# A change to a kernel

A Trainium2 kernel in Tile. Each change is traced through the code before it is run; then its result is given, and at the end why.

## The inputs

From the reference program:

~~~python
D_MODEL = 1024
BATCH = 1
SEQ = 256
DEPTH = 4
N_MIXERS = 3
MEM_LEN = 256
EPS = 1e-6
DA_HEADS = 8
DA_QK_DIM = 64
DA_V_DIM = 2 * DA_QK_DIM
Q_BLOCK = 128
REL_BUCKETS = 32
REL_MAX_DIST = 128
HG_EXPAND = 128
HG_HEADS = D_MODEL // HG_EXPAND
HG_V_DIM = D_MODEL // HG_HEADS
HG_CHUNK = 64
SG_CHUNK = 128
SG_GROUPS = 8
SG_WIDTH = D_MODEL
SG_GROUP_DIM = SG_WIDTH // SG_GROUPS
CA_HEADS = 4
CA_HEAD_DIM = D_MODEL // CA_HEADS
D_FF = int(math.ceil(8 * D_MODEL / 3 / 256)) * 256
N_A = (DEPTH + 2) // 3
N_B = (DEPTH + 1) // 3
N_C = DEPTH // 3
kernel_name = "hybrid_diffattn_hgrn2_gmlp_trunk"
_drawn_inputs = setup_inputs
def setup_inputs(seed: int = 0) -> dict:
    key = jax.random.key(seed)
    k = jax.random.split(key, 32)
    f32 = jnp.float32
    def nrm(kk, shape, scale):
        return jax.random.normal(kk, shape, f32) * scale
    def gain(kk, shape):
        return 1.0 + nrm(kk, shape, 0.02)
    D = D_MODEL
    return {
        "x": nrm(k[0], (BATCH, SEQ, D), 1.0),
        "mem": nrm(k[1], (BATCH, MEM_LEN, D), 1.0),
        "rel_bias": nrm(k[2], (DA_HEADS, REL_BUCKETS), 0.5),
        "norm_mix": gain(k[3], (DEPTH, D)),
        "norm_cross": gain(k[4], (DEPTH, D)),
        "norm_ffn": gain(k[5], (DEPTH, D)),
        "norm_mem": gain(k[6], (D,)),
        "norm_final": gain(k[7], (D,)),
        "da_w_in": nrm(k[8], (N_A, D, 3 * D), D ** -0.5),
        "da_w_out": nrm(k[9], (N_A, D, D), D ** -0.5),
        "da_lq1": nrm(k[10], (N_A, DA_QK_DIM), 0.1),
        "da_lk1": nrm(k[11], (N_A, DA_QK_DIM), 0.1),
        "da_lq2": nrm(k[12], (N_A, DA_QK_DIM), 0.1),
        "da_lk2": nrm(k[13], (N_A, DA_QK_DIM), 0.1),
        "da_subln": gain(k[14], (N_A, DA_V_DIM)),
        "hg_w_in": nrm(k[15], (N_B, D, 4 * D), D ** -0.5),
        "hg_w_out": nrm(k[16], (N_B, D, D), D ** -0.5),
        "hg_lower_bounds": nrm(k[17], (DEPTH, HG_HEADS * HG_EXPAND), 0.5),
        "hg_onorm": gain(k[18], (N_B, HG_V_DIM)),
        "sg_w_in": nrm(k[19], (N_C, D, 2 * SG_WIDTH), D ** -0.5),
        "sg_w_out": nrm(k[20], (N_C, SG_WIDTH, D), SG_WIDTH ** -0.5),
        "sg_vnorm": gain(k[21], (N_C, SG_WIDTH)),
        "sg_w_s": nrm(k[22], (N_C, SG_GROUPS, SG_CHUNK, SG_CHUNK), SG_CHUNK ** -0.5),
        "sg_b_s": 1.0 + nrm(k[23], (N_C, SG_GROUPS, SG_CHUNK), 0.1),
        "ca_w_q": nrm(k[24], (DEPTH, D, D), D ** -0.5),
        "ca_w_kv": nrm(k[25], (DEPTH, D, 2 * D), D ** -0.5),
        "ca_w_o": nrm(k[26], (DEPTH, D, D), D ** -0.5),
        "ffn_w_gu": nrm(k[27], (DEPTH, D, 2 * D_FF), D ** -0.5),
        "ffn_w_down": nrm(k[28], (DEPTH, D_FF, D), D_FF ** -0.5),
    }
def setup_inputs(seed=0):
    import zlib
    import numpy as np
    out = dict(_drawn_inputs(seed))
    spreads = {}
    factors = {'norm_cross': 8.0,
     'norm_mem': 8.0,
     'norm_final': 2.861,
     'da_subln': 2.945,
     'hg_lower_bounds': 4.333,
     'hg_onorm': 6.032,
     'sg_vnorm': 8.0}
    for name, (base, spread) in spreads.items():
        noise = np.random.default_rng([zlib.crc32(name.encode()), seed]).standard_normal(out[name].shape)
        drawn = base * np.exp(spread * noise) if base else spread * noise
        out[name] = __import__('jax').numpy.asarray(drawn.astype(out[name].dtype))
    for name, factor in factors.items():
        out[name] = (out[name] * factor).astype(out[name].dtype)
    return out
~~~

## The kernel

This version passes the check below. Parts that the changes do not touch are left out, as marked.

~~~python
import math
from contextlib import ExitStack
import numpy as np
import concourse.bass as bass
import concourse.tile as tile
from concourse import mybir
from concourse._compat import with_exitstack
F32 = mybir.dt.float32
F32R = mybir.dt.float32r
U8 = mybir.dt.uint8
AF = mybir.ActivationFunctionType
ALU = mybir.AluOpType
AX = mybir.AxisListType
P = 128
D = 1024
S = 256
DEPTH = 4
# ... lines 18 to 21 left out
N_RAW, N_SPL = 3, 3
# ... lines 23 to 33 left out
    runs, lo = [], 0
# ... lines 35 to 39 left out
def level_masks():
# ... lines 41 to 43 left out
    for e in range(7):
        half = 1 << e
        out.append((s // (2 * half) == t // (2 * half)) & ((s // half) % 2 == 0) & ((t // half) % 2 == 1))
    return np.ascontiguousarray(np.stack(out, 1).astype(np.float32))
class Trunk:
    def __init__(self, ctx, tc, a, out):
        self.tc, self.nc, self.a, self.out = tc, tc.nc, a, out
        pool = lambda name, **kw: ctx.enter_context(tc.tile_pool(name=name, **kw))
        self.pc = pool("const", bufs=1)
# ... lines 53 to 60 stand in the diff
        self.plan = []
    def slab(self, i, shape, dt=F32, name=None):
        return self.pslab.tile(shape, dt, tag=f"S{i}", name=name)
    def small(self, shape, name, dt=F32, bufs=None):
        return self.psm.tile(shape, dt, name=name, tag=name, bufs=bufs)
    def ps(self, name="ps"):
        return self.pps.tile([P, 512], F32, tag="ps", name=name)
    def plan_block(self, w, cols, nk):
        self.plan.append(len(self.units))
        for u in range(nk // 2):
            self.units.append((w, cols, u))
    def load_to(self, n):
        nc = self.nc
        while self.n_load < min(n, len(self.units)):
            w, cols, u = self.units[self.n_load]
            width = sum(c for _, c in cols)
            r = self.pw.tile([P, 2, width], F32, tag="raw", bufs=N_RAW, name="wraw")
            o = 0
            for c0, cw in cols:
                nc.sync.dma_start(
                    out=r[:, :, o : o + cw],
                    in_=w[u * 256 : (u + 1) * 256, c0 : c0 + cw].rearrange("(k p) n -> p k n", p=P),
                )
                o += cw
            self.raw[self.n_load] = r
            self.n_load += 1
# ... lines 87 to 104 left out
    def block(self, xh, xl, nk, mode, done, width=1024):
# ... lines 106 to 113 left out
        acc = {}
        def mm(key, k, kk, wh, wl, parts):
            first, last = k == 0, k == nk - 1
            if key not in acc:
                acc[key] = self.pacc.tile([P, 512], F32, tag="acc", name="acc")
# ... lines 119 to 159 left out
    def act_split(self, hi, lo, src, g=None):
        nc = self.nc
        if g is None:
            nc.scalar.copy(hi, src)
            nc.vector.tensor_tensor(lo, src, hi.bitcast(F32), op=ALU.subtract)
        else:
            nc.scalar.activation(hi, src, AF.Copy, scale=g)
            nc.vector.scalar_tensor_tensor(lo, src, g, hi.bitcast(F32), op0=ALU.mult, op1=ALU.subtract)
    def transpose_split(self, src, hi, lo, chunks, gain):
        nc = self.nc
        for c in range(0, len(chunks), 2):
            ps = self.ps("pst")
            two = chunks[c : c + 2]
            for i, (cs, _) in enumerate(two):
                for t in range(2):
                    nc.tensor.transpose(
                        ps[:, i * 256 + t * P : i * 256 + (t + 1) * P], src[:, t, cs * P : (cs + 1) * P], self.ident
                    )
            if gain is None:
                c0 = two[0][1]
                n = len(two)
                self.act_split(
# ... lines 182 to 184 left out
            else:
                for i, (_, cd) in enumerate(two):
                    self.act_split(hi[:, cd, :], lo[:, cd, :], ps[:, i * 256 : (i + 1) * 256], gain(cd))
    def power(self, out, ss, n):
        nc = self.nc
        nc.vector.tensor_scalar(out, ss, 1.0 / n, EPS, op0=ALU.mult, op1=ALU.add)
        nc.gpsimd.tensor_tensor(out, out, self.mhalf[:, : out.shape[1]], op=ALU.pow)
    def sumsq(self, acc, src):
        junk = self.small([P, 512], "junk", bufs=1)
# ... lines 194 to 206 stand in the diff
        nc, a, tc = self.nc, self.a, self.tc
# ... lines 208 to 220 stand in the diff
        nc.scalar.dma_start(out=g2[16:18, :], in_=a["da_subln"])
        nc.scalar.dma_start(out=g2[18:19, :], in_=a["hg_onorm"])
        self.ones = self.pc.tile([P, P], F32, name="ones")
# ... lines 224 to 226 left out
        self.masks = self.pc.tile([P, 8, P], U8, name="masks")
        mf = self.slab(7, [P, 8, P], name="masksf")
        nc.scalar.dma_start(out=mf, in_=a["c_masks"])
        nc.gpsimd.tensor_copy(self.masks, mf)
        self.G = self.pc.tile([P, P + 19], F32, name="G")
        ps = self.ps("psg")
        nc.tensor.transpose(ps[:, :P], g1, self.ident)
        nc.tensor.transpose(ps[:, P : P + 19], g2, self.ident[:19, :19])
# ... lines 235 to 244 left out
        m = self.small([P, 8], "lbm", bufs=1)
        nc.vector.tensor_reduce(m, lbr.rearrange("p l c -> p c l"), axis=AX.X, op=ALU.max)
        e = self.small([P, 4, 8], "lbe", bufs=1)
        nc.vector.tensor_tensor(e, lbr, m.unsqueeze(1).to_broadcast([P, 4, 8]), op=ALU.subtract)
        nc.scalar.activation(e, e, AF.Exp)
        z = self.small([P, 8], "lbz", bufs=1)
        nc.vector.tensor_reduce(z, e.rearrange("p l c -> p c l"), axis=AX.X, op=ALU.add)
        nc.vector.reciprocal(z, z)
        sm = self.small([P, 2, 8], "lbs", bufs=1)
        nc.vector.tensor_tensor(sm, e[:, 0:2, :], z.unsqueeze(1).to_broadcast([P, 2, 8]), op=ALU.mult)
        self.lb = self.pc.tile([P, 2, 8], F32, name="lb")
# ... lines 256 to 265 stand in the diff
        nc.vector.tensor_reduce(ls, pr.rearrange("p a l d -> p (a l) d"), axis=AX.X, op=ALU.add)
        nc.scalar.activation(ls, ls, AF.Exp)
        self.lam = self.pc.tile([P, 2], F32, name="lam")
        self.gsub = self.pc.tile([P, 2], F32, name="gsub")
        nc.vector.tensor_tensor(self.lam, ls[:, 0:2], ls[:, 2:4], op=ALU.subtract)
        for j in range(2):
            li = 0.8 - 0.6 * math.exp(-0.3 * (3 * j))
            nc.vector.tensor_scalar_add(self.lam[:, j : j + 1], self.lam[:, j : j + 1], li)
# ... lines 274 to 280 stand in the diff
            nc.gpsimd.tensor_copy(tb[:, 255 - hi : 256 - lo], rel[:, b : b + 1].to_broadcast([8, n]))
        self.tbd = self.pd.tile([8, 384], F32, name="tbd")
# ... lines 283 to 288 stand in the diff
                self.sumsq(ss[:, t, n : n + 1], self.mem[:, t, n * 512 : (n + 1) * 512])
        st = self.small([P, 2], "sst", bufs=2)
        nc.vector.tensor_reduce(st, ss, axis=AX.X, op=ALU.add)
        r = self.small([P, 2], "rstd", bufs=2)
        self.power(r, st, D)
        for t in range(2):
            nc.vector.tensor_scalar_mul(self.mem[:, t], self.mem[:, t], r[:, t : t + 1])
        self.mh = self.slab(0, [P, 8, 256], F32R, name="mh")
        self.ml = self.slab(1, [P, 8, 256], F32R, name="ml")
        self.transpose_split(self.mem, self.mh, self.ml, [(c, c) for c in range(8)], self.g_mem)
    def begin_norm(self, pair, gain):
        self.xh = self.slab(pair, [P, 8, 256], F32R, name="xh")
        self.xl = self.slab(pair + 1, [P, 8, 256], F32R, name="xl")
        self.xss = self.small([P, 2, 2], "ss", bufs=2)
        self.xgain = gain
    def norm_half(self, n):
        for t in range(2):
            self.sumsq(self.xss[:, t, n : n + 1], self.x[:, t, n * 512 : (n + 1) * 512])
        self.transpose_split(self.x, self.xh, self.xl, [(c, c) for c in range(4 * n, 4 * n + 4)], self.xgain)
        if n == 1:
            st = self.small([P, 2], "sst", bufs=2)
            self.nc.vector.tensor_reduce(st, self.xss, axis=AX.X, op=ALU.add)
            self.rstd = self.small([P, 2], "rstd", bufs=2)
            self.power(self.rstd, st, D)
    def into_x(self, pair, gain):
# ... lines 314 to 316 left out
        def done(t, n, ps):
            xs = self.x[:, t, n * 512 : (n + 1) * 512]
            nc.vector.tensor_tensor(xs, ps, xs, op=ALU.add)
            if t == 1:
                if gain is not None:
# ... lines 322 to 325 left out
    def final_half(self, n):
        nc = self.nc
        if n == 0:
            self.xss = self.small([P, 2, 2], "ss", bufs=2)
        for t in range(2):
            self.sumsq(self.xss[:, t, n : n + 1], self.x[:, t, n * 512 : (n + 1) * 512])
        if n == 1:
            st = self.small([P, 2], "sst", bufs=2)
            nc.vector.tensor_reduce(st, self.xss, axis=AX.X, op=ALU.add)
            r = self.small([P, 2], "rstd", bufs=2)
            self.power(r, st, D)
            y = self.slab(9, [P, 2, D], name="y")
            for t in range(2):
                for n in range(2):
                    c = slice(n * 512, (n + 1) * 512)
                    nc.vector.scalar_tensor_tensor(
                        y[:, t, c], self.x[:, t, c], r[:, t : t + 1], self.gfin[:, c], op0=ALU.mult, op1=ALU.mult
                    )
                    nc.sync.dma_start(
                        out=self.out[0].rearrange("(t p) d -> p t d", p=P)[:, t, c], in_=y[:, t, c]
                    )
# ... lines 347 to 366 stand in the diff
        bias = self.slab(12, [P, NH, 256], name="bias")
        if l == 0:
            self.make_bias(bias)
        else:
            nc.scalar.dma_start(out=bias, in_=self.biasd)
        v = self.slab(11, [P, 2, D], name="dv")
        kt = self.slab(10, [P, 8, 256], name="dk")
        qt = self.slab(9, [P, 8, 256], name="dq")
        xh, xl = self.chunks(self.xh), self.chunks(self.xl)
        rstd = self.rstd
        def done_k(b, ps):
            nc.vector.tensor_tensor(
                kt[:, 2 * b : 2 * b + 2, :], ps.rearrange("p (c t) -> p c t", c=2),
                self.rb.unsqueeze(1).to_broadcast([P, 2, 256]), op=ALU.mult,
            )
        def done_q(b, ps):
# ... lines 383 to 443 stand in the diff
        nc = self.nc
# ... lines 445 to 451 stand in the diff
            nc.tensor.matmul(ps, lhsT=flip, rhs=rev[:, h : h + 2, :], start=True, stop=True)
# ... lines 453 to 470 stand in the diff
                    c = slice((hp * 2 + h) * P, (hp * 2 + h + 1) * P)
                    nc.vector.scalar_tensor_tensor(
                        ov[:, h, t, :], pv[:, h, t, :], r[:, i : i + 1], times[:, t, c], op0=ALU.mult, op1=ALU.mult
                    )
        self.transpose_split(o, oh, ol, [(2 * hp, 2 * hp), (2 * hp + 1, 2 * hp + 1)], lambda c: gain)
    def hgrn2(self, l, fill):
        nc = self.nc
        rstd = self.rstd
        xh, xl = self.chunks(self.xh), self.chunks(self.xl)
        q = self.slab(9, [P, 8, 256], name="hq")
        f = self.slab(10, [P, 8, 256], name="hf")
# ... lines 482 to 488 stand in the diff
        def done_g(t, n, ps):
            nc.scalar.activation(g[:, t, n * 512 : (n + 1) * 512], ps, AF.Silu, scale=rstd[:, t : t + 1])
        def done_f(b, ps):
            fs = f[:, 2 * b : 2 * b + 2, :]
            nc.vector.tensor_tensor(
                fs, ps.rearrange("p (c t) -> p c t", c=2), self.rb.unsqueeze(1).to_broadcast([P, 2, 256]), op=ALU.mult
            )
            nc.scalar.activation(fs, fs, AF.Sigmoid)
            for c in (2 * b, 2 * b + 1):
                nc.vector.tensor_scalar(
                    f[:, c, :], f[:, c, :], self.lb[:, 1, c : c + 1], self.lb[:, 0, c : c + 1], op0=ALU.mult, op1=ALU.add
                )
            nc.vector.tensor_scalar(kk[:, 2 * b : 2 * b + 2, :], fs, -1.0, 1.0, op0=ALU.mult, op1=ALU.add)
        def done_q(b, ps):
            qs = q[:, 2 * b : 2 * b + 2, :]
            nc.vector.tensor_tensor(
# ... lines 505 to 556 stand in the diff
            pso = self.ps("pso")
            for i in range(2):
                h = 2 * hp + i
                oo = i * 256
                hv = slice(h * P, (h + 1) * P)
                nc.tensor.matmul(pso[:, oo : oo + P], lhsT=A[:, 0, h, :], rhs=v[:, 0, hv], start=True, stop=True)
                nc.tensor.matmul(pso[:, oo + P : oo + 256], lhsT=A01[:, h, :], rhs=v[:, 0, hv], start=True, stop=False)
                nc.tensor.matmul(pso[:, oo + P : oo + 256], lhsT=A[:, 1, h, :], rhs=v[:, 1, hv], start=False, stop=True)
            if hp == 0:
                oh = self.slab(10, [P, 8, 256], F32R, name="oh")
                ol = self.slab(11, [P, 8, 256], F32R, name="ol")
            self.heads_out(o, pso, hp, oh, ol, self.g_on, g)
        fill()
        self.block(self.chunks(oh), self.chunks(ol), 8, "A", self.into_x(5, self.g_cross(l)))
    def sgu(self, l, fill):
        nc, a = self.nc, self.a
        rstd = self.rstd
        xh, xl = self.chunks(self.xh), self.chunks(self.xl)
        u = self.slab(9, [P, 8, 256], name="su")
        v = self.slab(10, [P, 2, D], name="sv")
# ... lines 577 to 582 left out
        nc.gpsimd.affine_select(
            out=w, in_=w, compare_op=ALU.is_ge, fill=0.0, base=0, pattern=[[0, 8], [-1, P]], channel_multiplier=1
        )
        for hq in range(2):
            ps = self.ps("psw")
            for i in range(4):
                nc.tensor.transpose(ps[:, i * P : (i + 1) * P], w[:, hq * 4 + i, :], self.ident)
            nc.scalar.copy(wT[:, hq * 4 : hq * 4 + 4, :], ps.rearrange("p (g t) -> p g t", g=4))
        ss = self.small([P, 2, 2], "vss", bufs=1)
        def done_v(t, n, ps):
            vs = v[:, t, n * 512 : (n + 1) * 512]
# ... lines 594 to 604 stand in the diff
        rv = self.small([P, 2], "vr", bufs=1)
        self.power(rv, st, D)
# ... lines 607 to 615 stand in the diff
                gi = 2 * gp + i
                for t in range(2):
# ... lines 618 to 621 left out
                nc.vector.scalar_tensor_tensor(
                    y[:, gi, :].rearrange("p (t s) -> p t s", t=2),
                    ps[:, i * 256 : (i + 1) * 256].rearrange("p (t s) -> p t s", t=2),
                    self.g_v(gi),
# ... lines 626 to 660 stand in the diff
            nc.vector.tensor_tensor(mx, mx, nsc, op=ALU.mult)
            for t in range(2):
                nc.scalar.activation(
                    e[:, t, :], ps[:, t * 256 : (t + 1) * 256], AF.Exp,
                    bias=mx[:, t : t + 1], scale=sc[:, t : t + 1], accum_out=sm[:, t : t + 1],
                )
            nc.vector.reciprocal(sm, sm)
            for t in range(2):
                nc.vector.tensor_scalar_mul(e[:, t, :], e[:, t, :], sm[:, t : t + 1])
            pst = self.ps("pse")
            for m in range(2):
                for t in range(2):
# ... lines 673 to 689 stand in the diff
        nc = self.nc
        rstd = self.rstd
# ... lines 692 to 694 left out
        xh, xl = self.chunks(self.xh), self.chunks(self.xl)
        c0 = 0
        for bi, w in enumerate(self.FFN_COLS):
            h = tmp[:, bi % 2]
            def done(t, n, ps):
                hs = h[:, t, :w]
                if n == 0:
                    nc.scalar.activation(hs, ps[:, :w], AF.Silu, scale=rstd[:, t : t + 1])
                else:
                    nc.vector.scalar_tensor_tensor(hs, ps[:, :w], rstd[:, t : t + 1], hs, op0=ALU.mult, op1=ALU.mult)
            self.block(xh, xl, 8, "A", done, width=2 * w)
# ... lines 706 to 712 left out
        last = l == DEPTH - 1
        if last:
            self.gfin = self.pslab.tile([P, D], F32, tag="S2", name="gfin")
            nc.scalar.dma_start(out=self.gfin, in_=self.a["norm_final"].partition_broadcast(P))
        self.block(
            lambda k: hh[k // 8][:, k % 8, :], lambda k: hl[k // 8][:, k % 8, :], DFF // P, "A",
            self.into_x(5, None if last else self.g_mix(l + 1)),
        )
    def make_plan(self):
        a = self.a
        full = [(0, 1024)]
# ... lines 724 to 746 stand in the diff
                self.plan_block(a["ffn_w_gu"][l], [(c0, w), (DFF + c0, w)], 8)
                c0 += w
# ... lines 749 to 765 stand in the diff
    ctx.enter_context(tc.nc.allow_non_contiguous_dma(reason="broadcast and transposed small loads"))
    Trunk(ctx, tc, args, out).run()
_INS = [
    "x", "mem", "rel_bias", "norm_mix", "norm_cross", "norm_ffn", "norm_mem", "norm_final",
    "da_w_in", "da_w_out", "da_lq1", "da_lk1", "da_lq2", "da_lk2", "da_subln",
    "hg_w_in", "hg_w_out", "hg_lower_bounds", "hg_onorm",
    "sg_w_in", "sg_w_out", "sg_vnorm", "sg_w_s", "sg_b_s",
    "ca_w_q", "ca_w_kv", "ca_w_o", "ffn_w_gu", "ffn_w_down",
]
def build(shapes):
# ... lines 776 to 780 left out
    out = nc.dram_tensor("out_0_dram", (1, S, D), F32, kind="ExternalOutput").ap()
# ... lines 782 to 784 left out
def constants():
    return {"c_ident": np.eye(P, dtype=np.float32), "c_flip": np.eye(P, dtype=np.float32)[::-1].copy(), "c_masks": level_masks()}
# ... lines 787 to 793 left out
~~~

## The check

Each version is built for the chip and then run in the instruction-level simulator with its race detector on. The run must end, and the outputs must be finite and agree with the reference within bounds. A version can fail by a data race, a semaphore race, a deadlock, NaN or inf, wrong values, a read of memory that it has not written, or a refusal by the build. The simulator fills memory that was never written with NaN and refuses most reads of bytes that still belong to an earlier tile. Tile gives a tile its slot at its first write; tiles of one tag take their slots in the order in which the code first writes them, while other ready work may be reordered; a deadlock over slots is found when the kernel is built.

## Change 1, to the kernel above

~~~diff
--- before.py
+++ after.py
@@ -53,8 +53,8 @@
         self.pslab = pool("slab", bufs=1)
         self.pw = pool("w", bufs=1)
         self.psm = pool("small", bufs=4)
-        self.pacc = pool("acc", bufs=5, space=bass.MemoryType.PSUM)
-        self.pps = pool("ps", bufs=3, space=bass.MemoryType.PSUM)
+        self.pacc = pool("acc", bufs=4, space=bass.MemoryType.PSUM)
+        self.pps = pool("ps", bufs=4, space=bass.MemoryType.PSUM)
         self.pd = pool("scratch", bufs=1, space=bass.MemoryType.DRAM)
         self.units, self.n_load, self.n_split, self.n_used = [], 0, 0, 0
         self.raw, self.spl = {}, {}
@@ -194,13 +194,13 @@
         self.nc.scalar.activation(junk[:, : src.shape[1]], src, AF.Square, accum_out=acc)
     def rows(self, rstd):
         nc = self.nc
-        dg = self.small([P, 2, P], "dg", bufs=1)
+        rb = self.small([P, 256], "rb", bufs=1)
+        dg = rb.rearrange("p (t d) -> p t d", t=2)
         ps = self.ps("psr")
         for t in range(2):
             nc.vector.tensor_scalar_mul(dg[:, t, :], self.ident, rstd[:, t : t + 1])
         for t in range(2):
             nc.tensor.matmul(ps[:, t * P : (t + 1) * P], lhsT=self.ones, rhs=dg[:, t, :], start=True, stop=True)
-        rb = self.small([P, 256], "rb", bufs=1)
         nc.vector.tensor_copy(rb, ps[:, :256])
         return rb
     def consts(self):
@@ -208,13 +208,15 @@
         self.ident = self.pc.tile([P, P], F32, name="ident")
         nc.sync.dma_start(out=self.ident, in_=a["c_ident"])
         self.x = self.pc.tile([P, 2, D], F32, name="x")
-        self.mem = self.slab(9, [P, 2, D], name="mem")
-        nc.sync.dma_start(out=self.x, in_=a["x"][0].rearrange("(t p) d -> p t d", p=P))
+        for n in range(2):
+            for t in range(2):
+                nc.sync.dma_start(
+                    out=self.x[:, t, n * 512 : (n + 1) * 512], in_=a["x"][0, t * P : (t + 1) * P, n * 512 : (n + 1) * 512]
+                )
         gx = [a["norm_mix"], a["norm_cross"], a["norm_ffn"], a["hg_lower_bounds"]]
         g1 = self.slab(10, [P, P], name="g1")
         for i, g in enumerate(gx):
             nc.scalar.dma_start(out=g1[i * 32 : (i + 1) * 32, :], in_=g.rearrange("l (c p) -> (l c) p", p=P))
-        nc.sync.dma_start(out=self.mem, in_=a["mem"][0].rearrange("(t p) d -> p t d", p=P))
         g2 = self.slab(11, [19, P], name="g2")
         nc.scalar.dma_start(out=g2[0:8, :], in_=a["norm_mem"].rearrange("(c p) -> c p", p=P))
         nc.scalar.dma_start(out=g2[8:16, :], in_=a["sg_vnorm"].rearrange("l (c p) -> (l c) p", p=P))
@@ -256,10 +258,12 @@
         nc.vector.tensor_tensor(self.lb[:, 0, :], sm[:, 0, :], sm[:, 1, :], op=ALU.add)
         nc.vector.tensor_tensor(self.lb[:, 0, :], self.lb[:, 0, :], sm[:, 0, :], op=ALU.subtract)
         nc.vector.tensor_scalar(self.lb[:, 1, :], self.lb[:, 0, :], -1.0, 1.0, op0=ALU.mult, op1=ALU.add)
-        lq = self.small([P, 4, 2, 64], "lq", bufs=1)
+        st = self.slab(8, [P, 1280], name="start")
+        self.flip = st[:, 1152:1280]
+        lq = st[:, 0:512].rearrange("p (a l d) -> p a l d", a=4, l=2)
         for i, n in enumerate(("da_lq1", "da_lk1", "da_lq2", "da_lk2")):
             nc.scalar.dma_start(out=lq[:, i], in_=a[n].partition_broadcast(P))
-        pr = self.small([P, 2, 2, 64], "lqp", bufs=1)
+        pr = st[:, 512:768].rearrange("p (a l d) -> p a l d", a=2, l=2)
         for i in range(2):
             nc.vector.tensor_tensor(pr[:, i], lq[:, 2 * i], lq[:, 2 * i + 1], op=ALU.mult)
         ls = self.small([P, 4], "lqs", bufs=1)
@@ -274,7 +278,7 @@
             nc.vector.tensor_scalar_mul(self.gsub[:, j : j + 1], self.g_sub[:, j : j + 1], 1.0 - li)
         rel = self.small([8, BUCKETS], "rel", bufs=1)
         nc.scalar.dma_start(out=rel, in_=a["rel_bias"])
-        tb = self.small([8, 384], "tb", bufs=1)
+        tb = st[:8, 768:1152]
         nc.gpsimd.memset(tb[:, 256:384], NEG)
         for b, lo, hi in bucket_runs():
             n = hi - lo + 1
@@ -283,6 +287,8 @@
         nc.scalar.dma_start(out=self.tbd, in_=tb)
     def memory(self):
         nc = self.nc
+        self.mem = self.slab(3, [P, 2, D], name="mem")
+        nc.scalar.dma_start(out=self.mem, in_=self.a["mem"][0].rearrange("(t p) d -> p t d", p=P))
         ss = self.small([P, 2, 2], "ss", bufs=2)
         for t in range(2):
             for n in range(2):
@@ -347,20 +353,21 @@
     def chunks(self, h):
         return lambda k: h[:, k, :]
     def mem_k(self, l):
-        nc = self.nc
-        self.kT = getattr(self, "kT", {})
-        kt = self.kT[l] = self.slab(2 + l % 2, [P, 8, 256], name=f"kT{l}")
+        kh = self.slab(2, [P, 8, 256], F32R, name=f"kh{l}")
+        kl = self.slab(4, [P, 8, 256], F32R, name=f"kl{l}")
+        self.kT = (kh, kl)
         def done(b, ps):
-            nc.scalar.copy(kt[:, 2 * b : 2 * b + 2, :], ps.rearrange("p (c t) -> p c t", c=2))
+            c = slice(2 * b, 2 * b + 2)
+            self.act_split(kh[:, c, :], kl[:, c, :], ps.rearrange("p (c t) -> p c t", c=2))
         self.block(self.chunks(self.mh), self.chunks(self.ml), 8, "B", done)
     def mem_v(self, l):
-        nc = self.nc
-        v = self.vm = self.slab(4, [P, 2, D], name=f"vm{l}")
+        vh = self.slab(3, [P, 2, D], F32R, name=f"vh{l}")
+        vl = self.slab(13, [P, 2, D], F32R, name=f"vl{l}")
+        self.vm = (vh, vl)
         def done(t, n, ps):
-            nc.scalar.copy(v[:, t, n * 512 : (n + 1) * 512], ps)
+            c = slice(n * 512, (n + 1) * 512)
+            self.act_split(vh[:, t, c], vl[:, t, c], ps)
         self.block(self.chunks(self.mh), self.chunks(self.ml), 8, "A", done)
-    def head_norm(self, o_ps, o, ss, hs, n_per):
-        pass
     def diff_attention(self, l, fill):
         nc, j = self.nc, l // 3
         rel = lambda c: self.rstd[:, c : c + 1]
@@ -383,61 +390,88 @@
             nc.scalar.copy(qt[:, 2 * b : 2 * b + 2, :], ps.rearrange("p (c t) -> p c t", c=2))
         def done_v(t, n, ps):
             nc.scalar.mul(v[:, t, n * 512 : (n + 1) * 512], ps, rstd[:, t : t + 1])
-        self.block(xh, xl, 8, "A", done_v)
         self.rb = self.rows(rstd)
         self.block(xh, xl, 8, "B", done_k)
         sc = self.small([P, 2], "dsc", bufs=1)
         nc.vector.tensor_scalar_mul(sc, rstd, 0.125)
         self.block(xh, xl, 8, "B", done_q)
-        e_all = self.slab(14, [P, 2, 2, 384], name="de")
-        at_all = self.slab(5, [P, 2, 2, 384], name="dat")
+        aT1 = self.slab(13, [P, 8, 256], name="daT1")
+        aT0 = self.slab(14, [P, 8, P], name="daT0")
+        s0 = self.small([P, 4, 2, 2], "ds0", bufs=1)
+        tiles = ((0, P), (1, 256))
+        for hp in range(4):
+            e_all = self.slab(7 + hp % 2, [P, 1536], name="de")
+            e = (
+                e_all[:, 0:512].rearrange("p (h c m) -> p h c m", h=2, c=2),
+                e_all[:, 512:1536].rearrange("p (h c m) -> p h c m", h=2, c=2),
+            )
+            lg0 = self.ps("pl0")
+            mx = self.small([P, 2, 4], "dmx", bufs=3)
+            sm = self.small([P, 2, 2, 2], "dsm", bufs=3)
+            for i in range(2):
+                h = 2 * hp + i
+                lg1 = self.ps("pl1")
+                for c in range(2):
+                    r = slice(c * 64, (c + 1) * 64)
+                    o0 = i * 256 + c * P
+                    nc.tensor.matmul(lg0[:, o0 : o0 + P], lhsT=qt[r, h, 0:P], rhs=kt[r, h, 0:P], start=True, stop=True)
+                    nc.tensor.matmul(
+                        lg1[:, c * 256 : (c + 1) * 256], lhsT=qt[r, h, P:256], rhs=kt[r, h, :], start=True, stop=True
+                    )
+                nc.vector.scalar_tensor_tensor(
+                    e[0][:, i], lg0[:, i * 256 : (i + 1) * 256].rearrange("p (c m) -> p c m", c=2), sc[:, 0:1],
+                    bias[:, h, P:256].unsqueeze(1).to_broadcast([P, 2, P]), op0=ALU.mult, op1=ALU.add,
+                )
+                nc.vector.scalar_tensor_tensor(
+                    e[1][:, i], lg1.rearrange("p (c m) -> p c m", c=2), sc[:, 1:2],
+                    bias[:, h, :].unsqueeze(1).to_broadcast([P, 2, 256]), op0=ALU.mult, op1=ALU.add,
+                )
+            for t, _ in tiles:
+                nc.vector.tensor_reduce(
+                    mx[:, t, :], e[t].rearrange("p h c m -> p (h c) m"), axis=AX.X, op=ALU.max, negate=True
+                )
+            for t, _ in tiles:
+                for i in range(2):
+                    for c in range(2):
+                        k = i * 2 + c
+                        nc.scalar.activation(
+                            e[t][:, i, c], e[t][:, i, c], AF.Exp, bias=mx[:, t, k : k + 1], accum_out=sm[:, t, i, c : c + 1]
+                        )
+            nc.vector.tensor_copy(s0[:, hp], sm[:, :, :, 0])
+            co = self.small([P, 2, 2], "dco", bufs=3)
+            nc.vector.reciprocal(co, sm[:, :, :, 1])
+            nc.vector.scalar_tensor_tensor(co, co, self.lam[:, j : j + 1], s0[:, hp], op0=ALU.mult, op1=ALU.mult)
+            for t, w in tiles:
+                for i in range(2):
+                    nc.vector.scalar_tensor_tensor(
+                        e[t][:, i, 0], e[t][:, i, 1], co[:, t, i : i + 1], e[t][:, i, 0], op0=ALU.mult, op1=ALU.subtract
+                    )
+            pt0, pt1 = self.ps("pat0"), self.ps("pat1")
+            for i in range(2):
+                nc.tensor.transpose(pt0[:, i * P : (i + 1) * P], e[0][:, i, 0], self.ident)
+                for b in range(2):
+                    o0 = i * 256 + b * P
+                    nc.tensor.transpose(pt1[:, o0 : o0 + P], e[1][:, i, 0, b * P : (b + 1) * P], self.ident)
+            c = slice(2 * hp, 2 * hp + 2)
+            nc.scalar.copy(aT0[:, c, :], pt0[:, :256].rearrange("p (h q) -> p h q", h=2))
+            nc.scalar.copy(aT1[:, c, :], pt1.rearrange("p (h q) -> p h q", h=2))
+        self.block(xh, xl, 8, "A", done_v)
+        if l == 0:
+            self.memory()
         o = self.slab(6, [P, 2, D], name="do")
-        oh = self.slab(7, [P, 8, 256], F32R, name="oh")
-        ol = self.slab(8, [P, 8, 256], F32R, name="ol")
         for hp in range(4):
             pso = self.ps("pso")
-            for h in (2 * hp, 2 * hp + 1):
-                e = e_all[:, h % 2]
-                lg = [self.ps("pl0"), self.ps("pl1")]
-                for c in range(2):
-                    r = slice(c * 64, (c + 1) * 64)
-                    nc.tensor.matmul(lg[c][:, 0:128], lhsT=qt[r, h, 0:128], rhs=kt[r, h, 0:128], start=True, stop=True)
-                    nc.tensor.matmul(lg[c][:, 128:384], lhsT=qt[r, h, 128:256], rhs=kt[r, h, :], start=True, stop=True)
-                mx = self.small([P, 2, 2], "dmx", bufs=3)
-                sm = self.small([P, 2, 2], "dsm", bufs=3)
-                for c in range(2):
-                    nc.vector.scalar_tensor_tensor(
-                        e[:, c, 0:128], lg[c][:, 0:128], sc[:, 0:1], bias[:, h, 128:256], op0=ALU.mult, op1=ALU.add
-                    )
-                    nc.vector.scalar_tensor_tensor(
-                        e[:, c, 128:384], lg[c][:, 128:384], sc[:, 1:2], bias[:, h, :], op0=ALU.mult, op1=ALU.add
-                    )
-                nc.vector.tensor_reduce(mx[:, :, 0], e[:, :, 0:128], axis=AX.X, op=ALU.max, negate=True)
-                nc.vector.tensor_reduce(mx[:, :, 1], e[:, :, 128:384], axis=AX.X, op=ALU.max, negate=True)
-                for c in range(2):
-                    for t, cs in ((0, slice(0, 128)), (1, slice(128, 384))):
-                        nc.scalar.activation(
-                            e[:, c, cs], e[:, c, cs], AF.Exp, bias=mx[:, c, t : t + 1], accum_out=sm[:, c, t : t + 1]
-                        )
-                nc.vector.reciprocal(sm, sm)
-                nc.vector.tensor_scalar_mul(sm[:, 1, :], sm[:, 1, :], self.lam[:, j : j + 1])
-                at = at_all[:, 0, h % 2]
-                atT = at_all[:, 1, h % 2]
-                for t, cs in ((0, slice(0, 128)), (1, slice(128, 384))):
-                    nc.vector.tensor_scalar_mul(e[:, 1, cs], e[:, 1, cs], sm[:, 1, t : t + 1])
-                    nc.vector.scalar_tensor_tensor(
-                        at[:, cs], e[:, 0, cs], sm[:, 0, t : t + 1], e[:, 1, cs], op0=ALU.mult, op1=ALU.subtract
-                    )
-                pst = self.ps("pat")
-                for b in range(3):
-                    nc.tensor.transpose(pst[:, b * P : (b + 1) * P], at[:, b * P : (b + 1) * P], self.ident)
-                nc.scalar.copy(atT, pst[:, :384])
-                oo = (h % 2) * 256
+            for i in range(2):
+                h = 2 * hp + i
+                oo = i * 256
                 hv = slice(h * P, (h + 1) * P)
-                nc.tensor.matmul(pso[:, oo : oo + P], lhsT=atT[:, 0:P], rhs=v[:, 0, hv], start=True, stop=True)
-                nc.tensor.matmul(pso[:, oo + P : oo + 256], lhsT=atT[:, P : 2 * P], rhs=v[:, 0, hv], start=True, stop=False)
-                nc.tensor.matmul(pso[:, oo + P : oo + 256], lhsT=atT[:, 2 * P :], rhs=v[:, 1, hv], start=False, stop=True)
-            self.heads_out(o, pso, hp, oh, ol, self.gsub[:, j : j + 1], None)
+                nc.tensor.matmul(pso[:, oo : oo + P], lhsT=aT0[:, h, :], rhs=v[:, 0, hv], start=True, stop=True)
+                nc.tensor.matmul(pso[:, oo + P : oo + 256], lhsT=aT1[:, h, 0:P], rhs=v[:, 0, hv], start=True, stop=False)
+                nc.tensor.matmul(pso[:, oo + P : oo + 256], lhsT=aT1[:, h, P:256], rhs=v[:, 1, hv], start=False, stop=True)
+            if hp == 0:
+                oh = self.slab(7, [P, 8, 256], F32R, name="oh")
+                ol = self.slab(8, [P, 8, 256], F32R, name="ol")
+            self.heads_out(o, pso, hp, oh, ol, self.gsub[:, j : j + 1], None, s0[:, hp])
         fill()
         self.block(self.chunks(oh), self.chunks(ol), 8, "A", self.into_x(5, self.g_cross(l)))
     def make_bias(self, bias):
@@ -445,7 +479,7 @@
         rev = self.slab(14, [P, NH, 256], name="biasrev")
         src = bass.AP(self.tbd.tensor, self.tbd.offset, [[1, P], [384, NH], [1, 256]])
         nc.scalar.dma_start(out=rev, in_=src)
-        flip = self.small([P, P], "flip", bufs=1)
+        flip = self.flip
         nc.scalar.dma_start(out=flip, in_=self.a["c_flip"])
         for h in range(0, NH, 2):
             ps = self.ps("psb")
@@ -453,18 +487,26 @@
             nc.scalar.copy(bias[:, h : h + 2, :], ps.rearrange("p (h m) -> p h m", h=2))
         self.biasd = self.pd.tile([P, NH, 256], F32, name="biasd")
         nc.scalar.dma_start(out=self.biasd, in_=bias)
-    def heads_out(self, o, pso, hp, oh, ol, gain, times):
+    def heads_out(self, o, pso, hp, oh, ol, gain, times, s0=None):
         nc = self.nc
         ov = o[:, :, hp * 256 : (hp + 1) * 256].rearrange("p t (h d) -> p h t d", h=2)
         pv = pso.rearrange("p (h t d) -> p h t d", h=2, t=2)
         ss = self.small([P, 4], "hss", bufs=2)
-        for i in range(4):
-            self.sumsq(ss[:, i : i + 1], pso[:, i * P : (i + 1) * P])
+        for h in range(2):
+            for t in range(2):
+                self.sumsq(ss[:, t * 2 + h : t * 2 + h + 1], pv[:, h, t, :])
+        if s0 is not None:
+            rs = self.small([P, 4], "hrs", bufs=2)
+            nc.vector.reciprocal(rs, s0.rearrange("p t h -> p (t h)"))
+            for _ in range(2):
+                nc.vector.tensor_tensor(ss, ss, rs, op=ALU.mult)
         r = self.small([P, 4], "hr", bufs=2)
         self.power(r, ss, P)
+        if s0 is not None:
+            nc.vector.scalar_tensor_tensor(r, r, -1.0, rs, op0=ALU.mult, op1=ALU.mult)
         for h in range(2):
             for t in range(2):
-                i = h * 2 + t
+                i = t * 2 + h
                 if times is None:
                     nc.vector.tensor_scalar_mul(ov[:, h, t, :], pv[:, h, t, :], r[:, i : i + 1])
                 else:
@@ -482,7 +524,7 @@
         kk = self.slab(11, [P, 8, 256], name="hk")
         sfx = self.slab(12, [P, 8, 256], name="hs")
         v = self.slab(14, [P, 2, D], name="hv")
-        g = self.slab(2, [P, 2, D], name="hg")
+        g = self.slab(3, [P, 2, D], name="hg")
         nc.gpsimd.memset(sfx, 1.0)
         def done_v(t, n, ps):
             nc.scalar.mul(v[:, t, n * 512 : (n + 1) * 512], ps, rstd[:, t : t + 1])
@@ -505,52 +547,54 @@
                 qs, ps.rearrange("p (c t) -> p c t", c=2), self.rb.unsqueeze(1).to_broadcast([P, 2, 256]), op=ALU.mult
             )
             nc.scalar.activation(qs, qs, AF.Silu)
-        self.block(xh, xl, 8, "A", done_v)
-        self.block(xh, xl, 8, "A", done_g)
         self.rb = self.rows(rstd)
         self.block(xh, xl, 8, "B", done_q)
         self.block(xh, xl, 8, "B", done_f)
-        qe = self.slab(5, [P, 8, 256], name="qe")
-        ke = self.slab(6, [P, 8, 256], name="ke")
+        qe = self.slab(4, [P, 8, 256], name="qe")
+        ke = self.slab(13, [P, 8, 256], name="ke")
         nc.gpsimd.memset(qe, 0.0)
         nc.gpsimd.memset(ke, 0.0)
         A = self.slab(7, [P, 2, 8, P], name="hA")
         A01 = self.slab(8, [P, 8, P], name="hA01")
         nc.gpsimd.memset(A, 0.0)
-        def scores(qs, ks, lev):
+        def scores(qs, ks, lev, hq):
             for t in range(2):
-                for hq in range(2):
+                ps = self.ps("psa")
+                for i in range(4):
+                    h = hq * 4 + i
+                    ts = slice(t * P, (t + 1) * P)
+                    nc.tensor.matmul(ps[:, i * P : (i + 1) * P], lhsT=ks[:, h, ts], rhs=qs[:, h, ts], start=True, stop=True)
+                nc.vector.copy_predicated(
+                    A[:, t, hq * 4 : hq * 4 + 4, :],
+                    self.masks[:, lev, :].unsqueeze(1).to_broadcast([P, 4, P]),
+                    ps.rearrange("p (h t) -> p h t", h=4),
+                )
+        for hq in range(2):
+            scores(q, kk, 0, hq)
+        for lev in range(8):
+            half = 1 << lev
+            nb = 256 // (2 * half)
+            for hq in range(2):
+                view = lambda x: x[:, hq * 4 : hq * 4 + 4].rearrange("p h (b s e) -> p (h b) s e", s=2, e=half)
+                fv, sv, qv, kv, qev, kev = (view(x) for x in (f, sfx, q, kk, qe, ke))
+                nc.vector.tensor_tensor(qev[:, :, 1, :], qv[:, :, 1, :], fv[:, :, 1, :], op=ALU.mult)
+                nc.gpsimd.tensor_tensor(kev[:, :, 0, :], kv[:, :, 0, :], sv[:, :, 0, :], op=ALU.mult)
+                if lev < 7:
+                    tot = fv[:, :, 1, half - 1 : half].to_broadcast([P, 4 * nb, half])
+                    nc.gpsimd.tensor_tensor(sv[:, :, 0, :], sv[:, :, 0, :], tot, op=ALU.mult)
+                    tot = fv[:, :, 0, half - 1 : half].to_broadcast([P, 4 * nb, half])
+                    nc.vector.tensor_tensor(fv[:, :, 1, :], fv[:, :, 1, :], tot, op=ALU.mult)
+                    scores(qe, ke, lev + 1, hq)
+                else:
                     ps = self.ps("psa")
                     for i in range(4):
                         h = hq * 4 + i
-                        ts = slice(t * P, (t + 1) * P)
-                        nc.tensor.matmul(ps[:, i * P : (i + 1) * P], lhsT=ks[:, h, ts], rhs=qs[:, h, ts], start=True, stop=True)
-                    nc.vector.copy_predicated(
-                        A[:, t, hq * 4 : hq * 4 + 4, :],
-                        self.masks[:, lev, :].unsqueeze(1).to_broadcast([P, 4, P]),
-                        ps.rearrange("p (h t) -> p h t", h=4),
-                    )
-        scores(q, kk, 0)
-        for lev in range(8):
-            half = 1 << lev
-            nb = 256 // (2 * half)
-            view = lambda x: x.rearrange("p h (b s e) -> p (h b) s e", s=2, e=half)
-            fv, sv, qv, kv, qev, kev = (view(x) for x in (f, sfx, q, kk, qe, ke))
-            nc.vector.tensor_tensor(qev[:, :, 1, :], qv[:, :, 1, :], fv[:, :, 1, :], op=ALU.mult)
-            nc.gpsimd.tensor_tensor(kev[:, :, 0, :], kv[:, :, 0, :], sv[:, :, 0, :], op=ALU.mult)
-            if lev < 7:
-                tot = fv[:, :, 1, half - 1 : half].to_broadcast([P, 8 * nb, half])
-                nc.gpsimd.tensor_tensor(sv[:, :, 0, :], sv[:, :, 0, :], tot, op=ALU.mult)
-                tot = fv[:, :, 0, half - 1 : half].to_broadcast([P, 8 * nb, half])
-                nc.vector.tensor_tensor(fv[:, :, 1, :], fv[:, :, 1, :], tot, op=ALU.mult)
-                scores(qe, ke, lev + 1)
-            else:
-                for hq in range(2):
-                    ps = self.ps("psa")
-                    for i in range(4):
-                        h = hq * 4 + i
-                        nc.tensor.matmul(ps[:, i * P : (i + 1) * P], lhsT=ke[:, h, 0:P], rhs=qe[:, h, P:256], start=True, stop=True)
+                        nc.tensor.matmul(
+                            ps[:, i * P : (i + 1) * P], lhsT=ke[:, h, 0:P], rhs=qe[:, h, P:256], start=True, stop=True
+                        )
                     nc.scalar.copy(A01[:, hq * 4 : hq * 4 + 4, :], ps.rearrange("p (h t) -> p h t", h=4))
+        self.block(xh, xl, 8, "A", done_v)
+        self.block(xh, xl, 8, "A", done_g)
         o = self.slab(9, [P, 2, D], name="ho")
         psos = []
         for hp in range(4):
@@ -594,11 +638,14 @@
             nc.scalar.activation(vs, ps, AF.Gelu, scale=rstd[:, t : t + 1])
             self.sumsq(ss[:, t, n : n + 1], vs)
         def done_u(b, ps):
-            us = u[:, 2 * b : 2 * b + 2, :]
+            c = slice(2 * b, 2 * b + 2)
+            us = u[:, c, :]
             nc.vector.tensor_tensor(
                 us, ps.rearrange("p (c t) -> p c t", c=2), self.rb.unsqueeze(1).to_broadcast([P, 2, 256]), op=ALU.mult
             )
             nc.scalar.activation(us, us, AF.Gelu)
+            nc.vector.tensor_tensor(y[:, c, :], y[:, c, :], us, op=ALU.mult)
+            self.act_split(oh[:, c, :], ol[:, c, :], y[:, c, :])
         self.block(xh, xl, 8, "A", done_v)
         st = self.small([P, 2], "vst", bufs=1)
         nc.vector.tensor_reduce(st, ss, axis=AX.X, op=ALU.add)
@@ -607,9 +654,6 @@
         for t in range(2):
             nc.vector.tensor_scalar_mul(v[:, t], v[:, t], rv[:, t : t + 1])
         self.rb = self.rows(rstd)
-        self.block(xh, xl, 8, "B", done_u)
-        oh = self.slab(7, [P, 8, 256], F32R, name="oh")
-        ol = self.slab(8, [P, 8, 256], F32R, name="ol")
         for gp in range(4):
             ps = self.ps("psm")
             for i in range(2):
@@ -626,35 +670,40 @@
                     bb[:, gi, :].unsqueeze(1).to_broadcast([P, 2, P]),
                     op0=ALU.mult, op1=ALU.add,
                 )
-            c = slice(2 * gp, 2 * gp + 2)
-            nc.vector.tensor_tensor(y[:, c, :], y[:, c, :], u[:, c, :], op=ALU.mult)
-            self.act_split(oh[:, c, :], ol[:, c, :], y[:, c, :])
+        oh = self.slab(7, [P, 8, 256], F32R, name="oh")
+        ol = self.slab(8, [P, 8, 256], F32R, name="ol")
+        self.block(xh, xl, 8, "B", done_u)
         fill()
         self.block(self.chunks(oh), self.chunks(ol), 8, "A", self.into_x(5, self.g_cross(l)))
-    def cross(self, l, fill):
-        nc = self.nc
-        rstd, kt, vm = self.rstd, self.kT[l], self.vm
-        qt = self.slab(9, [P, 8, 256], name="cq")
+    def cross(self, l):
+        nc = self.nc
+        rstd = self.rstd
+        kh, kl = self.kT
+        qh = self.slab(9, [P, 8, 256], F32R, name="cqh")
+        ql = self.slab(12, [P, 8, 256], F32R, name="cql")
         e_all = self.slab(10, [P, 4, 2, 256], name="ce")
-        eT_all = self.slab(11, [P, 4, 2, 256], name="ceT")
+        eh = self.slab(11, [P, 4, 2, 256], F32R, name="ceh")
+        el = self.slab(14, [P, 4, 2, 256], F32R, name="cel")
         sc = self.small([P, 2], "csc", bufs=1)
         nsc = self.small([P, 2], "cns", bufs=1)
         nc.vector.tensor_scalar_mul(sc, rstd, 0.0625)
         nc.vector.tensor_scalar_mul(nsc, rstd, -0.0625)
         def done_q(b, ps):
-            nc.scalar.copy(qt[:, 2 * b : 2 * b + 2, :], ps.rearrange("p (c t) -> p c t", c=2))
+            c = slice(2 * b, 2 * b + 2)
+            self.act_split(qh[:, c, :], ql[:, c, :], ps.rearrange("p (c t) -> p c t", c=2))
         self.block(self.chunks(self.xh), self.chunks(self.xl), 8, "B", done_q)
-        oh = self.slab(7, [P, 8, 256], F32R, name="oh")
-        ol = self.slab(8, [P, 8, 256], F32R, name="ol")
         for h in range(4):
-            e, eT = e_all[:, h], eT_all[:, h]
+            e = e_all[:, h]
             ps = self.ps("psl")
             for t in range(2):
+                n = 0
                 for d in range(2):
-                    nc.tensor.matmul(
-                        ps[:, t * 256 : (t + 1) * 256], lhsT=qt[:, 2 * h + d, t * P : (t + 1) * P], rhs=kt[:, 2 * h + d, :],
-                        start=d == 0, stop=d == 1,
-                    )
+                    for q_, k_ in ((qh, kh), (qh, kl), (ql, kh)):
+                        nc.tensor.matmul(
+                            ps[:, t * 256 : (t + 1) * 256], lhsT=q_[:, 2 * h + d, t * P : (t + 1) * P],
+                            rhs=k_[:, 2 * h + d, :], start=n == 0, stop=n == 5,
+                        )
+                        n += 1
             mx = self.small([P, 2], "cmx", bufs=3)
             sm = self.small([P, 2], "csm", bufs=3)
             nc.vector.tensor_reduce(mx, ps.rearrange("p (t m) -> p t m", t=2), axis=AX.X, op=ALU.max)
@@ -673,17 +722,24 @@
                     nc.tensor.transpose(
                         pst[:, m * 256 + t * P : m * 256 + (t + 1) * P], e[:, t, m * P : (m + 1) * P], self.ident
                     )
-            nc.scalar.copy(eT, pst.rearrange("p (m t) -> p m t", m=2))
+            self.act_split(eh[:, h], el[:, h], pst.rearrange("p (m t) -> p m t", m=2))
+        self.mem_v(l)
+        vh, vl = self.vm
+        oh = self.slab(7, [P, 8, 256], F32R, name="oh")
+        ol = self.slab(8, [P, 8, 256], F32R, name="ol")
+        for h in range(4):
             pso = self.ps("pso")
             for d in range(2):
+                c = slice((2 * h + d) * P, (2 * h + d + 1) * P)
+                n = 0
                 for m in range(2):
-                    c = slice((2 * h + d) * P, (2 * h + d + 1) * P)
-                    nc.tensor.matmul(
-                        pso[:, d * 256 : (d + 1) * 256], lhsT=vm[:, m, c], rhs=eT[:, m, :], start=m == 0, stop=m == 1
-                    )
+                    for v_, e_ in ((vh, eh), (vh, el), (vl, eh)):
+                        nc.tensor.matmul(
+                            pso[:, d * 256 : (d + 1) * 256], lhsT=v_[:, m, c], rhs=e_[:, h, m, :], start=n == 0, stop=n == 5
+                        )
+                        n += 1
             c = slice(2 * h, 2 * h + 2)
             self.act_split(oh[:, c, :], ol[:, c, :], pso.rearrange("p (c t) -> p c t", c=2))
-        fill()
         self.block(self.chunks(oh), self.chunks(ol), 8, "A", self.into_x(5, self.g_ffn(l)))
     FFN_COLS = [512] * 5 + [256]
     def ffn(self, l):
@@ -724,23 +780,17 @@
         def cols(w, *idx):
             for i in idx:
                 self.plan_block(w, [(i * 1024, 1024)], 8)
-        cols(a["ca_w_kv"][0], 0)
         for l in range(DEPTH):
             if l % 3 == 0:
-                cols(a["da_w_in"][l // 3], 2, 1, 0)
-                cols(a["ca_w_kv"][l], 1)
-                cols(a["da_w_out"][l // 3], 0)
+                cols(a["da_w_in"][l // 3], 1, 0, 2)
             elif l % 3 == 1:
-                cols(a["hg_w_in"][0], 2, 3, 0, 1)
-                cols(a["ca_w_kv"][l], 1)
-                cols(a["hg_w_out"][0], 0)
+                cols(a["hg_w_in"][0], 0, 1, 2, 3)
             else:
                 cols(a["sg_w_in"][0], 1, 0)
-                cols(a["ca_w_kv"][l], 1)
-                cols(a["sg_w_out"][0], 0)
+            cols(a["ca_w_kv"][l], 0)
+            cols((a["da_w_out"], a["hg_w_out"], a["sg_w_out"])[l % 3][l // 3], 0)
             cols(a["ca_w_q"][l], 0)
-            if l + 1 < DEPTH:
-                cols(a["ca_w_kv"][l + 1], 0)
+            cols(a["ca_w_kv"][l], 1)
             cols(a["ca_w_o"][l], 0)
             c0 = 0
             for w in self.FFN_COLS:
@@ -749,17 +799,15 @@
             self.plan_block(a["ffn_w_down"][l], full, DFF // P)
     def run(self):
         self.make_plan()
-        self.load_to(1)
         self.consts()
-        self.memory()
+        self.load_to(N_RAW)
         self.begin_norm(5, self.g_mix(0))
         self.norm_half(0)
         self.norm_half(1)
-        self.mem_k(0)
         for l in range(DEPTH):
             mixer = (self.diff_attention, self.hgrn2, self.sgu)[l % 3]
-            mixer(l, lambda: self.mem_v(l))
-            self.cross(l, (lambda: self.mem_k(l + 1)) if l + 1 < DEPTH else (lambda: None))
+            mixer(l, lambda: self.mem_k(l))
+            self.cross(l)
             self.ffn(l)
 @with_exitstack
 def trunk_kernel(ctx: ExitStack, tc: tile.TileContext, args, out):
~~~

### Trace

1. Hunks in order.
- Pools: `pacc` 5→4 banks, `pps` (tag "ps") 3→4.
- `rows`: `dg` becomes a view of `rb`.
- `consts`: `x` in four DMAs; `st` (S8, 1280 fp32) holds `lq`, `pr`, `tb`, `flip`.
- `memory`: `mem` moves to S3, called inside layer 0.
- `mem_k`/`mem_v`: F32R hi/lo in S2, S4 / S3, S13.
- `diff_attention`: `lg0`, `lg1`, `pt0`, `pt1` in "ps"; `e_all` S7/S8; `aT1` S13, `aT0` S14; `s0`; V block moved later.
- `heads_out`: index `t*2+h`, rescale by `s0`.
- `hgrn2`: `g` S3, `qe` S4, `ke` S13; levels per `hq`.
- `sgu`: gating moved into `done_u`.
- `cross`: `qh` S9, `ql` S12, `eh` S11, `el` S14; three-term products; `mem_v` inside.
- `make_plan`, `run`: block order.

2. PSUM total: 4+4 = 8 banks, which fits. Does `block` need more than four "acc" tiles live? A 1024-wide block has four keys (t,n) or b = 0..3. The deciding lines 106–159 are left out.

3. `rows`: `tensor_scalar_mul(dg[:, t, :], ...)` writes both halves, the matmuls read `rhs=dg[:, t, :]`, and `tensor_copy(rb, ps[:, :256])` overwrites. The copy depends on both matmuls through `ps`, so that overwrite is ordered. The next `rows` call needs the single "rb" slot, whose readers (`done_k`, `done_q`/`done_f`, `done_u`) finish earlier in the code.

4. `st` ranges: 0:512, 512:768, 768:1152, 1152:1280, disjoint. `flip` is written by DMA and read in `make_bias`, before `e_all` with hp=1 takes S8. No read precedes its write.

5. Logit matmuls. `r = slice(c * 64, (c + 1) * 64)`: c=0 takes operands from partitions 0–63, c=1 from 64–127. The Trainium skill, "TensorE: Matmul & The Clock Gate", states that the row tile position follows the operands' start partition and that matmuls in distinct row groups run concurrently. So c=0 is row tile 0 and c=1 is row tile 64.
Before: `lg = [self.ps("pl0"), self.ps("pl1")]` and the outputs were `lg[c][...]`, one bank per row tile.
After, hp=0, i=0 (h=0), in PE order:
- c=0: `lg0[:, 0:128]`, rows 0–63, bank A
- c=0: `lg1[:, 0:256]`, rows 0–63, bank B
- c=1: `lg0[:, 128:256]`, rows 64–127, bank A
- c=1: `lg1[:, 256:512]`, rows 64–127, bank B
i=1: `lg0[:, 256:384]` from rows 0–63, `lg0[:, 384:512]` from rows 64–127, and a new `lg1` split the same way. hp=1, hp=2 and hp=3 repeat this with h=2..7.
Each output covers all 128 partitions, so both row tiles write every quadrant of one bank.

6. Does anything order the c=0 and c=1 writes to bank A? They touch disjoint columns, so there is no data dependency. Both inputs `qt` and `kt` are complete for head h before the first of them, so no wait on these operands falls between. Only one matmul, into bank B, sits between them on the PE queue. Tile gives two TensorE instructions queue order only; that is insufficient across row tiles of one tiling mode that write the same bank and quadrant, which need separate PSUM tiles, or a wait or an explicit drain between their writes. The Trainium skill, "PSUM — Partial Sum Buffer", states that different row tiles cannot access one bank at the same time, that software must synchronise them, and that such writes raised the collision error when measured. Start and end in program order does not mean the first has finished when the second starts. No line closes this: it is a PSUM bank conflict between unordered writes, first met in layer 0, hp=0, i=0.

7. "ps" slots in that loop: `lg0` (written first), `lg1` i=0, `lg1` i=1, then `pt0`, `pt1`: five tiles over four slots. `pt1` is first written after the Exp chain, which follows the VectorE reads of `lg0` and both `lg1`. Those slots are free by then, so no cycle forms. `start=True` at `lg0[:, 256:384]` clears only bits, and no group accumulates there.

8. Attention algebra. `mx[:, t, k]` with k = i*2+c matches `(h c)`. `co = (1/s1)·lam·s0`, and `e0 ← e1·co − e0 = −s0·(e0/s0 − lam·e1/s1)`. So `pso = −s0·o`. In `heads_out`, `ss·rs·rs` recovers Σo², and `r·(−1)·rs` gives `pso·r = o·rstd`. `s0[:, hp]` is [t, h], flattened `(t h)` = t*2+h, which agrees with `ss` and `i`. `aT1[:, h, 0:P]` is key block 0 against `v[:, 0]`, and `P:256` goes against `v[:, 1]`. The values are consistent.

9. Slabs in `diff_attention`. `aT0` takes S14 after `rev` is read in `make_bias`. `aT1` takes S13 after the previous layer's `vl` is read in `cross`; `ffn` lines 692–694 are left out. `o` in S6 follows the last `xl` read in the V block. `oh`/`ol` take S7/S8 after `e_all` with hp=2, 3 has been transposed. `memory()` writes `mh`/`ml` before `fill()` calls `mem_k(0)`; `mem` (S3) is read before `vh` takes S3.

10. `hgrn2`. `view` slices four heads, and `4 * nb` matches `(h b)`: lev 0 gives 512, lev 7 gives 4. Heads are independent, so the split by `hq` preserves values. `qe` (S4) follows `kl` of layer 0 and precedes `kl` of layer 1, written in `fill()`. `g` (S3) is read in `heads_out` before `vh`. `xh`/`xl` in S5/S6 now survive until `done_g`, since `qe`/`ke` left those slabs.

11. `sgu`. `y` is complete after the gp loop, and `done_u` multiplies by `us` and splits. The closure names `oh`, `ol` are bound before `self.block(..., done_u)`. Which slabs `y`, `w`, `wT`, `bb` use is in lines 577–582, left out.

12. `cross`. Each group has six matmuls with `start=n == 0`; the t=0 group closes before t=1 starts, so no open group loses its bits. All use K=128, one row tile. Operands are F32R, written by `act_split`. `gfin` takes S2 after `kh3` is read.

13. Plan against use. da: columns 1, 0, 2 = k, q, v. hg: 0, 1, 2, 3 = q, f, v, g. sg: 1, 0 = v, u. Then kv0 (`mem_k`), w_out, w_q, kv1 (`mem_v`), w_o. The order agrees. `load_to(N_RAW)` fills exactly three "raw" slots.

14. SBUF. S8 stays 8 KiB; `lq`, `lqp`, `tb`, `flip`, `dg` free 2+1+1.5+0.5+1 = 6 KiB. Whether S13 is new depends on left-out lines, so the total cannot be formed; the growth is at most about 2 KiB.

15. Weighing. The algebra, slot use and plan order close. The one open fault is in steps 5–6: row tiles 0 and 64 write the same bank of `lg0` and `lg1` with only queue order between them, on every trip and every schedule, starting in layer 0. A space refusal or an "acc" slot deadlock rests on unseen lines and ranks lower. The forecast is a PSUM bank conflict reported as a data race.

Verdict before the run: it fails with a data race (chance of passing: 17 in 100).

### Result

The version failed with a data race.

~~~text
PsumBankConflict: PSUM bank conflict (core 0): PE WRITE(pl0_725) and the earlier PE WRITE(pl0_725) both use PSUM bank 7, partitions 0-31, and nothing orders them: the earlier instruction is PE instruction #409 and engine PE is only synchronized with PE instructions through #372. PSUM collision: two Tensor Engine matmuls from different row tiles (stationary operands at SBUF partitions 0 and 64, tiling mode 64x128) write the same PSUM bank quadrant (partitions 0-127 and 0-127) without ordering. The PE array runs different row tiles of one tiling mode concurrently; on trn2 this is NRT error 1004 (PSUM_COLLISION) at 4 or more fp32 columns per matmul and silently wrong sums at 1-2 columns.
Prior Instruction I-729 :  PE Matmult wait:S[Activation_49]>=33 out=[dt.float32@pl0_725_set:[[512, 128], [1, 128]]] in=[dt.float32@dk_250_set:[[2048, 64], [1, 128]], dt.float32@dq_251_set:[[2048, 64], [1, 128]]] start_tensor_calc=True stop_tensor_calc=True tile_size=(64, 128) tile_position=(0, 0) 
Current Instruction I-731 :  PE Matmult out=[dt.float32@pl0_725_set+128:[[512, 128], [1, 128]]] in=[dt.float32@dk_250_set+131072:[[2048, 64], [1, 128]], dt.float32@dq_251_set+131072:[[2048, 64], [1, 128]]] start_tensor_calc=True stop_tensor_calc=True tile_size=(64, 128) tile_position=(64, 0)  update:S[PE_49]+=3
~~~

## Trying a fix

Steps 5 and 6 found this fault. The message's pl0_725 is `lg0` of layer 0: I-729 (row tile 0) and I-731 (row tile 64, offset 128) meet in bank 7, unordered. `lg1` has the same slip. Each `c` needs its own PSUM tile.

~~~diff
--- before.py
+++ after.py
@@ -406,25 +406,20 @@
                 e_all[:, 512:1536].rearrange("p (h c m) -> p h c m", h=2, c=2),
             )
-            lg0 = self.ps("pl0")
             mx = self.small([P, 2, 4], "dmx", bufs=3)
             sm = self.small([P, 2, 2, 2], "dsm", bufs=3)
             for i in range(2):
                 h = 2 * hp + i
-                lg1 = self.ps("pl1")
+                lg = [self.ps("pl0"), self.ps("pl1")]
                 for c in range(2):
                     r = slice(c * 64, (c + 1) * 64)
-                    o0 = i * 256 + c * P
-                    nc.tensor.matmul(lg0[:, o0 : o0 + P], lhsT=qt[r, h, 0:P], rhs=kt[r, h, 0:P], start=True, stop=True)
-                    nc.tensor.matmul(
-                        lg1[:, c * 256 : (c + 1) * 256], lhsT=qt[r, h, P:256], rhs=kt[r, h, :], start=True, stop=True
-                    )
-                nc.vector.scalar_tensor_tensor(
-                    e[0][:, i], lg0[:, i * 256 : (i + 1) * 256].rearrange("p (c m) -> p c m", c=2), sc[:, 0:1],
-                    bias[:, h, P:256].unsqueeze(1).to_broadcast([P, 2, P]), op0=ALU.mult, op1=ALU.add,
-                )
-                nc.vector.scalar_tensor_tensor(
-                    e[1][:, i], lg1.rearrange("p (c m) -> p c m", c=2), sc[:, 1:2],
-                    bias[:, h, :].unsqueeze(1).to_broadcast([P, 2, 256]), op0=ALU.mult, op1=ALU.add,
-                )
+                    nc.tensor.matmul(lg[c][:, 0:P], lhsT=qt[r, h, 0:P], rhs=kt[r, h, 0:P], start=True, stop=True)
+                    nc.tensor.matmul(lg[c][:, P:384], lhsT=qt[r, h, P:256], rhs=kt[r, h, :], start=True, stop=True)
+                for c in range(2):
+                    nc.vector.scalar_tensor_tensor(
+                        e[0][:, i, c], lg[c][:, 0:P], sc[:, 0:1], bias[:, h, P:256], op0=ALU.mult, op1=ALU.add
+                    )
+                    nc.vector.scalar_tensor_tensor(
+                        e[1][:, i, c], lg[c][:, P:384], sc[:, 1:2], bias[:, h, :], op0=ALU.mult, op1=ALU.add
+                    )
             for t, _ in tiles:
                 nc.vector.tensor_reduce(
~~~

Each `lg[c]` is written from one row tile only, and a reused slot waits for the VectorE reads of its old tile. A trip now first-writes six "ps" tiles over four slots: four `lg`, then `pt0` and `pt1`; the reads free them in order, so no cycle forms. Columns 0:384 fit one bank, and `e` keeps its layout. SBUF use is unchanged. A second fault in the large change, resting on left-out lines, is the main risk. Chance of passing: 80 in 100.

The patched version passed the check.

The run confirms that the attention values agree and that no race remains in the simulator, and the build passed, so no slot deadlock remains; the patched version was not run on a chip. The patch cures the fault for both logit tiles. It gives up the packing of `lg0` and `lg1`: a trip of `hp` takes four logit tiles where it took three, and eight `scalar_tensor_tensor` calls on them where it took four. The rest of the change stays.

## Why change 1 failed

The rule that decides the case comes from the message and from the Trainium skill, "PSUM — Partial Sum Buffer", which agree: different row tiles of one tiling mode may not write the same bank and quadrant at once, and software must order them. Disjoint columns do not help. The kernel before the change had the same partition slices but wrote `lg[c][...]`, one bank per row tile. A chip would be harmed: the same page measured error 1004 at 4 or more fp32 columns per matmul, and these write 128 and 256.

The trace in hindsight. Steps 5 and 6 decided it, and they hold: they listed the PE order and named the pair that the message reports. Steps 2, 9, 11 and 14 rested in part on left-out lines. Step 2 counts all of lines 106 to 159 as left out, but lines 114 to 118 are printed; they show one "acc" tile taken per key, and not when it is released. The failing run reached the simulator, so the space refusal and the "acc" slot deadlock did not occur. The patched version keeps the attention formulas, the slabs, the layout of `e` and the plan, and it passed the whole check, which supports steps 8 to 13 for this check. The second pair, on `lg1`, comes later in PE order than the reported one and does not appear in the message; the patched version no longer has it.

To carry over. When a change repacks matmul outputs into PSUM tiles and the operands are partition slices such as `slice(c * 64, (c + 1) * 64)`, list for each PSUM tile the start partitions of the operands that write it. Two different row tiles of one tiling mode that write the same quadrant of one bank need separate PSUM tiles or an order between their writes beyond queue order, even with disjoint columns.
